# A change to a kernel

A Trainium2 kernel in raw Bass. Each change is traced through the code before it is run; then its result is given, and at the end why.

## The inputs

From the reference program:

~~~python
D_MODEL = 1024
BATCH = 1
SEQ = 512
DEPTH = 2
N_EVEN = (DEPTH + 1) // 2
N_ODD = DEPTH // 2
A_HEADS = 8
HEAD_DIM = 64
A_WIDTH = A_HEADS * HEAD_DIM
ATTN_BLOCK = 128
B_WIDTH = D_MODEL // 2
B_BLOCKS = 8
B_BLOCK_DIM = B_WIDTH // B_BLOCKS
CONV_WIDTH = 4
RG_C = 8.0
IN_AB = 3 * A_WIDTH + A_HEADS + 2 * B_WIDTH
C_WIDTH = 2 * D_MODEL
C_GROUPS = 8
C_GROUP_DIM = C_WIDTH // C_GROUPS
C_CHUNK = 128
MEM_LEN = 256
X_HEADS = 4
X_HEAD_DIM = D_MODEL // X_HEADS
N_GROUPS = 4
EXPERTS_PER_GROUP = 8
N_EXPERTS = N_GROUPS * EXPERTS_PER_GROUP
TOP_K = 2
D_EXPERT = D_MODEL // 2
EPS = 1e-6
kernel_name = "hybrid_fox_rglru_gmlp_hmoe"
~~~

The reference program's inputs, by name, type and shape:

~~~text
x: float32 [1, 512, 1024]
mem: float32 [1, 256, 1024]
norm_mix: float32 [2, 1024]
norm_cross: float32 [2, 1024]
norm_mem: float32 [2, 1024]
norm_ffn: float32 [2, 1024]
ab_w_in: float32 [1, 1024, 2568]
ab_f_bias: float32 [1, 8]
ab_q_gain: float32 [1, 64]
ab_k_gain: float32 [1, 64]
ab_conv_w: float32 [1, 4, 512]
ab_conv_b: float32 [1, 512]
ab_wa: float32 [1, 8, 64, 64]
ab_ba: float32 [1, 512]
ab_wx: float32 [1, 8, 64, 64]
ab_bx: float32 [1, 512]
ab_lambda: float32 [1, 512]
ab_w_out: float32 [1, 1024, 1024]
c_w_in: float32 [1, 1024, 4096]
c_b_in: float32 [1, 4096]
c_v_gain: float32 [1, 2048]
c_w_s: float32 [1, 8, 128, 128]
c_b_s: float32 [1, 8, 128]
c_w_out: float32 [1, 2048, 1024]
x_wq: float32 [2, 1024, 1024]
x_wkv: float32 [2, 1024, 2048]
x_wo: float32 [2, 1024, 1024]
x_q_gain: float32 [2, 256]
x_k_gain: float32 [2, 256]
moe_wg: float32 [2, 1024, 4]
moe_bg: float32 [2, 4]
moe_we: float32 [2, 1024, 32]
moe_be: float32 [2, 32]
moe_w_gate: float32 [2, 32, 1024, 512]
moe_w_up: float32 [2, 32, 1024, 512]
moe_w_down: float32 [2, 32, 512, 1024]
~~~

## The kernel

This version passes the check below. Parts that the changes do not touch are left out, as marked.

~~~python
from contextlib import ExitStack
import concourse.bass as bass
from concourse import mybir
F32 = mybir.dt.float32
F32R = mybir.dt.float32r
U32 = mybir.dt.uint32
I32 = mybir.dt.int32
ACT = mybir.ActivationFunctionType
ALU = mybir.AluOpType
AX = mybir.AxisListType
P = 128
D = 1024
KD = D // P
T = 512
TM = T // P
MEM = 256
MM = MEM // P
LAYERS = 2
EPS = 1e-6
A_HEADS, A_DIM = 8, 64
A_PAIRS = A_HEADS // 2
PT_AT = [0, 512, 896, 1152]
PT_COLS = 1280
X_HEADS, X_DIM = 4, 256
A_W = A_HEADS * A_DIM
B_W = 512
CONV = 4
RG_C = 8.0
C_W = 2048
C_GROUPS, C_DIM = 8, 256
GROUPS, PER_GROUP = 4, 8
EXPERTS = GROUPS * PER_GROUP
FE = 512
KF = FE // P
SLOTS = 64
PASSES = T // SLOTS
BIG = 1e30
PAIRS = EXPERTS // 2
# ... lines 39 to 45 stand in the diff
STAGE = 3
THIN = (KD - 1) * (GROUPS + EXPERTS) + P
STEPS = 4
def dense_plan():
    plan, unit = {}, 0
    for layer in range(LAYERS):
        dense = ([("in", 10), ("out", 4)] if layer % 2 == 0 else [("cin", 16), ("cout", 8)])
        for name, units in dense + [("kv", 6), ("xq", 4), ("kv3", 2), ("xo", 4)]:
            plan[name, layer] = (unit, units)
            unit += units
        plan["moe", layer] = (unit, EXPERTS * 6)
        unit += EXPERTS * 6
    return plan
PLAN = dense_plan()
def ring_plan():
    where, nth, last, prev, loads = {}, {}, {}, {}, [0] * MOE_RING
    for (name, _), (u0, n) in PLAN.items():
        if name == "moe":
            last.pop(RING, None)
            last.pop(RING + 1, None)
        for unit in range(u0, u0 + n):
            s = unit % RING
            if name == "moe":
                s = (unit - u0) % MOE_RING
                s = (u0 + s) % RING if s < RING else s
            loads[s] += 1
            where[unit], nth[unit], prev[unit], last[s] = s, loads[s], last.get(s), unit
    return where, nth, prev
# ... lines 74 to 82 left out
def round_plan():
    names, half = [], {}
    for l in range(LAYERS):
        names += [("nmix", l, m) for m in range(TM)]
        if l % 2 == 0:
# ... lines 88 to 92 left out
            half.update(fox)
            names += [name for name, _ in fox]
            names += [("nmem", l, m) for m in range(MM)] + [("out", l, 1)]
        else:
            names += [("cin", l, c) for c in range(4)] + [("cin", l, c) for c in range(4, 8)]
            names += [("mix", l, c) for c in range(4)] + [("cout", l, 0)]
# ... lines 99 to 103 left out
        half.update({("xq", l, 0): 0, ("xq", l, 1): 1, ("kv", l, 3): 0, ("xo", l, 0): 0, ("xo", l, 1): 1})
# ... lines 105 to 107 left out
    for name in names:
        half.setdefault(name, 1 - last)
        last = half[name]
        nth[name] = used[last]
        used[last] += 1
    return {name: i for i, name in enumerate(names)}, half, nth
# ... lines 114 to 119 left out
NORMS = [(kind, l) for l in range(LAYERS) for kind in ("mix", "mem", "cross", "ffn")]
PACK = {}
PACKED = 0
for _name, _parts, _shape in (("fbias", A_HEADS, (1,)), ("qg", A_DIM, (1,)), ("kg", A_DIM, (1,)),
                              ("convw", P, (4, CONV)), ("convb", P, (4,)), ("bab", P, (4,)), ("bxb", P, (4,)),
                              ("lam", P, (4,)), ("xqg", P, (LAYERS, 2)), ("xkg", P, (LAYERS, 2)),
                              ("gcol", P, (LAYERS, KD)), ("ub", P, (16,)), ("vg", P, (16,)),
                              ("rbias", P, (LAYERS, GROUPS + EXPERTS))):
# ... lines 128 to 132 left out
def program(nc, A, out):
    ctx = ExitStack()
    with ctx:
# ... lines 136 to 151 left out
        def sem(name):
            return ctx.enter_context(nc.semaphore(name))
# ... lines 154 to 166 left out
        before = sb("before", [P, P])
# ... lines 168 to 281 left out
        yh = sb("yh", [P, D], F32R, over="acts", skip=0)
        yl = sb("yl", [P, D], F32R, over="acts", skip=4 * E)
        selT = sb("selT", [P, 2, T], F32R, over="acts", skip=8 * E)
# ... lines 285 to 295 left out
        ps = ctx.enter_context(nc.psum_tensor("ps", [P, 8, 512], F32))
# ... lines 297 to 314 left out
        S = {n: sem(n) for n in (
# ... lines 316 to 319 left out
            "mem_loaded v_pre v_out vbias_loaded bs_loaded v_scaled ws_loaded ws_masked ws_turned wsT_ready gt_ready gt_hi gt_lo "
            "g_sub g_exp e_sub e_exp cnt_ready tab_ready "
            "xn_hi xn_lo tabw_ready oh_ready x_gathered xg_ready sel_done selT_ready slot_w wcol_ready silu_done "
            "h_ready hT_done hT_ready yh_ready y_split mixed y_added"
        ).split()}
        over_full = [sem(f"over_full{l}") for l in range(LAYERS)]
        over_step = [sem(f"over_step{l}") for l in range(LAYERS)]
        chain, achain, pchain = sem("dve_chain"), sem("act_chain"), sem("pool_chain")
        settled = sem("settled")
        block = ctx.enter_context(nc.Block())
# ... lines 330 to 335 left out
        def dense_unit(name, l, u):
            if name == "cout":
                c, half = divmod(u, 2)
                return kcols(A["c_w_out"][0], 256 * c, 256)[:, 8 * half:8 * half + 8], 256
# ... lines 340 to 368 left out
        def after(eng, s, n):
            if not isinstance(n, int) or n > 0:
                eng.wait_ge(s, n)
# ... lines 372 to 392 left out
        def split_hi(act, pos, upto):
            for t in range(pos, upto):
# ... lines 395 to 397 left out
                after(act, w_used, t - STAGE + 1)
                act.activation(wh[:, t % STAGE, :], ring[:, unit % RING, 512 * s:512 * (s + 1)],
                               ACT.Copy).then_inc(wh_ready, 1)
            return max(pos, upto)
        def split_lo(dve, pos, upto):
            for t in range(pos, upto):
                unit, s = unit_of_step(t)
                dve.wait_ge(wh_ready, t + 1)
                dve.tensor_tensor(wl[:, t % STAGE, :], ring[:, unit % RING, 512 * s:512 * (s + 1)],
                                  wh[:, t % STAGE, :].bitcast(F32), ALU.subtract).then_inc(wl_ready, 1)
# ... lines 408 to 415 left out
        N_ITEMS = len(items_x)
# ... lines 417 to 426 left out
        @block.sync
        def _(sp):
            for m in range(TM):
                sp.dma_start(x[:, m, :], x_in[:, m, :]).then_inc(x_loaded[m], 16)
            def free_slot(unit, l):
# ... lines 432 to 438 left out
                elif SLOT[unit] == RING:
                    sp.wait_ge(w_used, STEPS * units_before(unit)[0])
                elif SLOT[unit] == RING + 1:
                    sp.wait_ge(acc_done, PLAIN["nffn", l, TM - 1] + 1)
            for (name, l), (u0, n) in PLAN.items():
# ... lines 444 to 449 left out
                for q in range(PAIRS):
# ... lines 451 to 457 left out
                with sp.If(n > SLOTS):
                    with sp.Fori(1, PASSES) as c:
                        with sp.If(n > c * SLOTS):
                            sp.wait_ge(stage_used, STAGES * PAIRS * (l + 1))
                            with sp.Fori(0, PAIRS) as e:
                                for part, k in enumerate((0, 10, 12)):
                                    sp.wait_ge(over_step[l], c * (OVER * PAIRS) + e * OVER + (1 - OVER * PAIRS + k))
                                    for j in range(4):
                                        src, cols = expert_unit(l, e, 4 * part + j)
                                        sp.dma_start(slot(u0 + j, cols), src).then_inc(over_full[l], 16)
                            sp.wait_ge(over_step[l], c * (OVER * PAIRS) + 1)
# ... lines 469 to 472 left out
        @block.tensor
        def _(pe):
            pe.wait_ge(consts_ready, 1)
            def begin(name):
                after(pe, taken[HALF[name]], NTH[name])
                return 4 * HALF[name]
            def dense(name, l, c, hi, lo, cols=512, flip=False, rows=TM, ready=None, between={}, k0=0):
                b = begin((name, l, c))
                per = 512 // cols
                for s in range(8):
# ... lines 483 to 486 left out
                    for kk in range(per):
# ... lines 488 to 490 left out
                        for m in range(rows):
                            for i, (w, a) in enumerate(((wh, hi), (wl, hi), (wh, lo))):
# ... lines 493 to 514 left out
            def thin(name, l, which):
                b = begin((name, l, 0))
                pe.wait_ge(S["small_lo"], which + 1)
                for k in range(KD):
                    for i, (w, a) in enumerate(((whs, ah), (wls, ah), (whs, al))):
# ... lines 520 to 522 left out
            def fox(l):
# ... lines 524 to 539 left out
                def tops(r):
                    def run():
# ... lines 542 to 546 left out
                        for t, i in enumerate(tiles):
                            for e in range(2):
                                d = slice(e * A_DIM, (e + 1) * A_DIM)
                                pe.matmul(ps[:, b + 2 * t + e, 0:(i + 1) * P], qTr[d, g, i * P:(i + 1) * P],
                                          kTr[d, g, 0:(i + 1) * P], start=True, stop=False)
                        for t, i in enumerate(tiles):
# ... lines 553 to 566 left out
                def scores(u):
# ... lines 568 to 571 left out
                    for e in range(2):
                        d = slice(e * A_DIM, (e + 1) * A_DIM)
# ... lines 574 to 579 left out
                def values(u):
# ... lines 581 to 584 left out
                    for part in range(2):
                        for e in range(2):
                            h = 2 * g + e
                            mm = pe.matmul(ps[e * A_DIM:(e + 1) * A_DIM, fox_out(g) + part, j * P:T],
                                           (v0[:, j, h * A_DIM:(h + 1) * A_DIM], ones[:, 0:A_DIM])[part], fox_pt(g, e, j),
# ... lines 590 to 620 left out
            def gmlp(l):
# ... lines 622 to 626 left out
                pe.wait_ge(S["wsT_ready"], 1)
                for r in range(4):
                    b = begin(("mix", l, r))
# ... lines 630 to 640 left out
            def cross(l):
# ... lines 642 to 657 left out
                t0, h0, q0 = N_ITEMS * l, X_HEADS * l, KD * l
                def turn(j):
                    pe.wait_ge(heads_ready, n0 + 3 + j // 4)
                    if j >= 2:
                        pe.wait_ge(S["q_out"], q0 + (j - 1 if j < 4 else j))
# ... lines 663 to 665 left out
                def scores(n):
                    h, i = items_x[n]
                    if i == 0:
                        pe.wait_ge(S["q_out"], q0 + max(2 * h + 2, 4))
# ... lines 670 to 683 left out
                def values(h):
# ... lines 685 to 687 left out
                    for half in range(2):
                        for j in range(MM):
                            mm = pe.matmul(ps[:, O_BANK + half, :],
                                           xv[:, j, h * X_DIM + half * P:h * X_DIM + (half + 1) * P], ptX[h % 2][:, j, :],
# ... lines 692 to 708 left out
                    if n % 2 and n < 8:
                        turn(4 + n // 2)
                    if n % TM == 0 and n:
                        values(n // TM - 1)
                def heads_out(h):
                    return lambda: pe.wait_ge(S["o_copied"], h0 + h + 1)
                def first():
                    pe.wait_ge(S["p_done"], t0 + N_ITEMS)
                    heads_out(0)()
                dense("xo", l, 0, ah, al, between={0: first, 1: lambda: values(X_HEADS - 1), 2: heads_out(1), 4: heads_out(2),
                                                   6: heads_out(3)})
                dense("xo", l, 1, ah, al)
            def gather(b, bank, block):
                for kk in range(2):
                    k = 2 * block + kk
                    for m in range(TM):
                        for i, a in enumerate((xnh, xnl)):
                            mm = pe.matmul(ps[:, bank, kk * 256:(kk + 1) * 256], a[:, m, k * P:(k + 1) * P],
                                           oh[:, b % 2, m, :], start=(m == 0 and i == 0), stop=(m == TM - 1 and i == 1))
                return mm
            def slot_weights(b, r, w):
                for m in range(TM):
                    mm = pe.matmul(ps[:, UP, 0:4].rearrange("p (e j) -> p e j", j=2), oh[:, b % 2, m, r * P:(r + 1) * P], w(m),
                                   start=(m == 0), stop=(m == TM - 1))
                return mm
            def slots_T(b, r):
                for m in range(TM):
# ... lines 736 to 746 stand in the diff
                    for p in range(2):
                        mm = pe.matmul(ps[p * SLOTS:(p + 1) * SLOTS, bank, :],
                                       xg[:, b % 2, k, r * P + p * SLOTS:r * P + (p + 1) * SLOTS], w(p)[:, k % 4, :],
                                       start=(k == 0), stop=(k == KD - 1))
                return mm
            def hidden_T():
                for k in range(KF):
                    mm = pe.transpose(ps[:, TURN, k * P:(k + 1) * P], hh[:, k * P:(k + 1) * P], ident[:, :])
                return mm
            def down(part, w):
                for k in range(2 * part, 2 * part + 2):
                    for half in range(2):
                        for p in range(2):
                            mm = pe.matmul(ps[p * SLOTS:(p + 1) * SLOTS, Y + half, :],
                                           hT[:, k, p * SLOTS:(p + 1) * SLOTS], w(p)[:, k % 2, 512 * half:512 * (half + 1)],
                                           start=(k == 0), stop=(k == KF - 1))
                return mm
            def experts(l):
                u0 = PLAN["moe", l][0]
                q0, b0 = PAIRS * l, BATCHES * l
                all_taken(pe, ("nmix", l + 1, 0))
                def unit(q, stage, p):
                    return u0 + 2 * STAGES * q + 2 * stage + p
                def loaded(q, stage):
                    for p in range(2):
                        u = unit(q, stage, p)
                        pe.wait_ge(ring_full[SLOT[u]], 16 * NTH_LOAD[u])
                    return lambda p: slot(unit(q, stage, p), 512 if stage < 4 else 1024)
                def do_gather(b, block, bank):
                    if block == 0:
# ... lines 777 to 782 stand in the diff
                        pe.wait_ge(S["tabw_ready"], l + 1)
                    pe.wait_ge(S["oh_ready"], b0 + q // 2 + 1)
                    after(pe, S["h_ready"], q0 + q)
# ... lines 786 to 806 stand in the diff
                        if part == 0:
                            after(pe, S["silu_done"], q0 + q)
                    elif part == 0:
                        after(pe, S["h_ready"], q0 + q)
                        pe.wait_ge(S["wcol_ready"], q0 + q + 1)
                    w = loaded(q, 2 * bank + part)
                    hidden_in(bank, q // 2, q % 2, part, w).then_inc(stage_used, 1)
                def do_down(q, part):
                    if part == 0:
                        pe.wait_ge(S["hT_ready"], q0 + q + 1)
                        after(pe, S["y_added"], 4 * (q0 + q))
                    down(part, loaded(q, 4 + part)).then_inc(stage_used, 1)
                def pair(q):
# ... lines 820 to 837 stand in the diff
                        pe.wait_ge(S["xg_ready"], 4 * b0 + 4)
                        for g in range(C_GROUPS):
                            mm = pe.transpose(ps[:, MIX + g // 4, (g % 4) * P:(g % 4 + 1) * P], wsn[:, g, :], ident[:, :])
                        mm.then_inc(S["ws_turned"], 1)
# ... lines 842 to 847 stand in the diff
                    if q + 1 < PAIRS:
                        do_weights(q + 1)
                        do_slots(q + 1)
                    do_down(q, 0)
# ... lines 852 to 857 stand in the diff
                do_gather(0, 2, MIX + 1)
                for q in range(PAIRS - 1):
                    pair(q)
# ... lines 861 to 870 stand in the diff
                        with pe.If(n > c * SLOTS):
                            with pe.Fori(0, PAIRS) as e:
                                at_ = lambda k: c * (OVER * PAIRS) + e * OVER + (1 - OVER * PAIRS + k)
                                def fetched(part):
                                    pe.wait_ge(over_full[l], c * (192 * PAIRS) + e * 192 + (64 * (part + 1) - 192 * PAIRS))
                                pe.wait_ge(over_step[l], at_(3))
                                for k in range(KD):
                                    for m in range(TM):
                                        for i, a in enumerate((xnh, xnl)):
                                            mm = pe.matmul(ps[:, MIX + k // 4, k % 4 * P:(k % 4 + 1) * P],
                                                           a[:, m, k * P:(k + 1) * P], oh[:, 0, m, 0:P],
                                                           start=(m == 0 and i == 0), stop=(m == TM - 1 and i == 1))
                                mm.then_inc(over_step[l], 1)
                                pe.wait_ge(over_step[l], at_(5))
                                slot_weights(0, 0, lambda m: tew[:, 0:2, m, :])
                                slots_T(0, 0).then_inc(over_step[l], 1)
                                pe.wait_ge(over_step[l], at_(9))
                                fetched(0)
                                hidden_in(GATE, 0, 0, 0, lambda p: slot(u0 + p, 512))
                                hidden_in(GATE, 0, 0, 1, lambda p: slot(u0 + 2 + p, 512)).then_inc(over_step[l], 1)
                                pe.wait_ge(over_step[l], at_(11))
                                fetched(1)
                                hidden_in(UP, 0, 0, 0, lambda p: slot(u0 + p, 512))
                                hidden_in(UP, 0, 0, 1, lambda p: slot(u0 + 2 + p, 512)).then_inc(over_step[l], 1)
                                pe.wait_ge(over_step[l], at_(13))
                                hidden_T().then_inc(over_step[l], 1)
                                pe.wait_ge(over_step[l], at_(15))
# ... lines 898 to 900 left out
                                for m in range(TM):
                                    pe.wait_ge(over_step[l], at_(18 + 2 * m))
                                    mix(0, m, MIX).then_inc(over_step[l], 1)
                            pe.wait_ge(over_step[l], c * (OVER * PAIRS) + 1)
# ... lines 905 to 907 left out
            for l in range(LAYERS):
# ... lines 909 to 932 left out
        @block.scalar
        def _(act):
# ... lines 935 to 949 left out
            def tile_square(src, m, throwaway):
                after(act, squares, nsq[0])
# ... lines 952 to 957 left out
            def x_square_after_experts(l, m):
                act.wait_ge(S["y_added"], TM * (PAIRS * (l + 1) - 1) + m + 1)
                tile_square(x, m, junk)
            def tile_hi(name, dst, m, kts, k0=0):
                b = round_done(act, name)
                src = ps[:, b:b + -(-kts // 4), :].rearrange("p a (k n) -> p (a k) n", n=P)
                act.activation(dst[:, k0:k0 + kts, m * P:(m + 1) * P], src, ACT.Copy).then_inc(hi_ready, 1)
# ... lines 965 to 976 left out
            def head_squares(name, tiles, dim):
                b = round_done(act, name)
                for m in range(tiles):
                    after(act, sq_used, sqs[0] - 1)
# ... lines 981 to 983 left out
            def copy_out(name, dst, tiles, func=ACT.Copy, bias=None):
# ... lines 985 to 990 left out
            def fox(l):
                act.wait_ge(consts_ready, 2)
                act.wait_ge(S["small_loaded0"], 16)
                act.activation(thin_view(whs)[:, :, 0:A_HEADS], wsmall[:, :, 0:A_HEADS], ACT.Copy)\
# ... lines 995 to 1005 left out
                def c_keys():
                    b = round_done(act, ("cT", l, 0))
                    act.activation(ckey[:, :], ps[:, b, 0:TM * A_HEADS], ACT.Copy).then_inc(took(("cT", l, 0)), 1)
                def q_out():
                    b = round_done(act, ("qT", l, 0))
                    for dst in (qTr, qT):
                        for g in range(A_PAIRS):
                            ins = act.activation(dst[:, g, :], ps[:, b + g, :], ACT.Copy, scale=qg[:, :])
                    ins.then_inc(took(("qT", l, 0)), 1)
                    act.wait_ge(S["rows_clear"], 1)
                    act.activation(negcr[0:A_HEADS, :], negc[:, :], ACT.Copy).then_inc(S["c_rows"], 1)
# ... lines 1017 to 1023 left out
                act.activation(negm[0:A_HEADS, :], ps[0:A_HEADS, b, :], ACT.Copy).then_inc(took(("mT", l, 0)), 1)
                split_next()
                copy_out(("in", l, 4), lambda m: gbT[:, m, :], range(4), ACT.Gelu_apprx_tanh)
                for g, (dst, bias) in enumerate(((xbT, bab), (iT, bxb))):
# ... lines 1028 to 1052 left out
                def output_hi(g):
                    act.wait_ge(S["fo_copied"], g + 1)
                    act.activation(ah[:, g, :], ov[:, g % 2, :], ACT.Copy).then_inc(S["fo_hi"], 1)
                def rec_his():
                    act.wait_ge(S["fo_done"], A_PAIRS - 1)
                    for m in range(4):
                        act.wait_ge(S["rec_ready"], m + 1)
                        act.activation(ah[:, 4 + m, :], gbT[:, m, :], ACT.Copy).then_inc(S["rec_hi"], 1)
# ... lines 1061 to 1070 left out
            def gmlp(l):
# ... lines 1072 to 1095 left out
                for kt in range(16):
                    act.wait_ge(S["gt_ready"], kt + 1)
                    act.activation(gh[:, kt, :], gt[:, kt % 2, :], ACT.Copy).then_inc(S["gt_hi"], 1)
# ... lines 1099 to 1101 left out
            def cross(l):
# ... lines 1103 to 1111 left out
                t0, h0, q0 = N_ITEMS * l, X_HEADS * l, KD * l
                def turned(j):
                    act.wait_ge(S["q_turned"], q0 + j + 1)
                    act.activation(xqT[:, j, :], ps[:, Q_BANK[j], :], ACT.Copy, scale=xqg[:, l, j % 2:j % 2 + 1])\
# ... lines 1116 to 1132 left out
                                   accum_out=rsum[:, n:n + 1]).then_inc(S["p_done"], 1)
                def copies(n):
                    h, i = items_x[n]
                    act.wait_ge(S["pt_done"], t0 + n + 1)
                    if h >= 2:
                        act.wait_ge(S["o_done"], h0 + h - 1)
                    act.activation(ptX[h % 2][:, :, i * P:(i + 1) * P],
                                   ps[:, PT_BANK[n % 2], 0:MEM].rearrange("p (j n) -> p j n", n=P),
                                   ACT.Copy).then_inc(S["pt_copied"], 1)
                def output_hi(h):
                    act.wait_ge(S["o_done"], h0 + h + 1)
                    act.activation(ah[:, 2 * h:2 * h + 2, :], ps[:, O_BANK:O_BANK + 2, :], ACT.Copy).then_inc(S["o_hi"], 1)
                for n in range(2):
                    exps(n)
                for n in range(N_ITEMS):
                    if n + 2 < N_ITEMS:
                        exps(n + 2)
                    copies(n)
                    if n % 2 and n < 8:
                        turned(4 + n // 2)
                    if n % TM == 1 and n > 1:
                        output_hi(n // TM - 1)
                output_hi(X_HEADS - 1)
                split(("xo", l), 0)
                split(("xo", l), 1)
            def silu():
                return act.activation(sg[:, :], ps[:, GATE, :], ACT.Silu)
            def hidden_copy():
# ... lines 1161 to 1166 stand in the diff
                    act.activation(xnh[:, m, :], xn[:, m, :], ACT.Copy).then_inc(S["xn_hi"], 1)
                b = round_done(act, ("route", l, 0))
                act.activation(lgT[:, :], ps[0:GROUPS + EXPERTS, b, :], ACT.Copy).then_inc(took(("route", l, 0)), 1)
                act.wait_ge(S["g_sub"], l + 1)
                act.activation(gee[:, :, :], ge[:, :, :], ACT.Exp).then_inc(S["g_exp"], 1)
                act.wait_ge(S["e_sub"], l + 1)
                act.activation(ex[:, :, :], ed[:, :, :], ACT.Exp).then_inc(S["e_exp"], 1)
                def gathered(b, block, bank):
                    act.wait_ge(S["x_gathered"], 4 * (b0 + b) + block + 1)
                    act.activation(xg[:, b % 2, 2 * block:2 * block + 2, :],
                                   ps[:, bank, :].rearrange("p (k n) -> p k n", n=4 * SLOTS), ACT.Copy)\
                       .then_inc(S["xg_ready"], 1)
                def pair(q):
                    b = q // 2
                    more = b + 1 < BATCHES
                    if q == 0:
                        gathered(0, 3, Y + 1)
                    act.wait_ge(stage_used, STAGES * (q0 + q) + 2)
                    after(act, S["h_ready"], q0 + q)
                    silu().then_inc(S["silu_done"], 1)
                    if q == 0 and l + 1 < LAYERS:
                        act.wait_ge(S["ws_turned"], 1)
                        act.activation(wsT[:, :, :], ps[:, MIX:MIX + 2, :].rearrange("p a (g n) -> p (a g) n", n=P),
                                       ACT.Copy).then_inc(S["wsT_ready"], 1)
                    if more:
                        gathered(b + 1, 2 * (q % 2), GATHER)
                    act.wait_ge(S["hT_done"], q0 + q + 1)
                    after(act, stage_used, STAGES * (q0 + q))
# ... lines 1195 to 1201 stand in the diff
                gathered(0, 1, Y)
                gathered(0, 2, MIX + 1)
                for q in range(PAIRS - 1):
                    pair(q)
                act.wait_ge(S["tab_ready"], l + 1)
                n = act.value_load(mosti[0:1, 0:1], min_val=0, max_val=T)
                pair(PAIRS - 1)
                with act.If(n > SLOTS):
                    with act.Fori(1, PASSES) as c:
                        with act.If(n > c * SLOTS):
                            with act.Fori(0, PAIRS) as e:
                                at_ = lambda k: c * (OVER * PAIRS) + e * OVER + (1 - OVER * PAIRS + k)
                                act.wait_ge(over_step[l], at_(4))
                                act.activation(xg[:, 0, :, 0:P],
                                               ps[:, MIX:MIX + 2, :].rearrange("p a (k n) -> p (a k) n", n=P), ACT.Copy)\
                                   .then_inc(over_step[l], 1)
                                act.wait_ge(over_step[l], at_(10))
                                silu().then_inc(over_step[l], 1)
                                act.wait_ge(over_step[l], at_(14))
                                hidden_copy().then_inc(over_step[l], 1)
                                act.wait_ge(over_step[l], at_(16))
                                results_hi().then_inc(over_step[l], 1)
                            act.wait_ge(over_step[l], c * (OVER * PAIRS) + 1)
                            settle(act)
                        act.nop()
                act.nop()
            for l in range(LAYERS):
# ... lines 1229 to 1238 left out
                act.activation(thin_view(whs), wsmall[:, :, :], ACT.Copy).then_inc(S["small_hi"], 1)
                norm("nffn", l, lambda m: x_square(2 * l + 1, m))
                experts(l)
            for m in range(TM):
                act.wait_ge(S["y_added"], TM * (PAIRS * LAYERS - 1) + m + 1)
                act.dma_start(x_out[:, m, :], x[:, m, :]).then_inc(out_stored, 16)
            act.wait_ge(out_stored, 16 * TM)
        @block.vector
        def _(dve):
# ... lines 1248 to 1292 left out
            def tile_lo(name, hi, lo, m, kts):
# ... lines 1294 to 1297 left out
                dve.tensor_tensor(lo[:, 0:kts, m * P:(m + 1) * P], src,
                                  hi[:, 0:kts, m * P:(m + 1) * P].bitcast(F32), ALU.subtract).then_inc(took(name), 1)
# ... lines 1300 to 1331 left out
            def fox(l):
                dve.wait_ge(S["small_hi"], 1)
                dve.tensor_tensor(thin_view(wls)[:, :, 0:A_HEADS], wsmall[:, :, 0:A_HEADS],
                                  thin_view(whs)[:, :, 0:A_HEADS].bitcast(F32), ALU.subtract).then_inc(S["small_lo"], 1)
# ... lines 1336 to 1350 left out
                def f_sums():
                    dve.wait_ge(S["f_ln"], 2)
                    link(dve.tensor_tensor(zf[:, :], zf[:, :], ef[:, :], ALU.subtract))
                    dve.tensor_tensor_scan(negc[:, :], onecol[0:A_HEADS, :].to_broadcast([A_HEADS, T]), zf[:, :], 0.0,
                                           ALU.mult, ALU.subtract).then_inc(S["negc_ready"], 1)
                    link(dve.tensor_tensor(spl[:, :], lam2[:, :], spl[:, :], ALU.subtract))
# ... lines 1357 to 1362 left out
                def maxima(r):
                    g, tiles = TOPS[r]
                    b = round_done(dve, ("top", l, r))
                    for t, i in enumerate(tiles):
# ... lines 1367 to 1424 left out
                def output(g):
                    dve.wait_ge(S["fo_done"], g + 1)
                    after(dve, S["fo_copied"], g)
                    dve.reciprocal(osum[:, :], ps[:, fox_out(g) + 1, :]).then_inc(S["fo_ready"], 1)
                    dve.wait_ge(S["fo_ready"], g + 1)
                    after(dve, S["fo_hi"], g - 1)
                    after(dve, S["fo_lo"], g - 1)
                    dve.tensor_tensor(ov[:, g % 2, :], ps[:, fox_out(g), :], osum[:, :], ALU.mult).then_inc(S["fo_copied"], 1)
                def output_lo(g):
                    dve.wait_ge(S["fo_copied"], g + 1)
                    dve.wait_ge(S["fo_hi"], g + 1)
                    dve.tensor_tensor(al[:, g, :], ov[:, g % 2, :], ah[:, g, :].bitcast(F32),
                                      ALU.subtract).then_inc(S["fo_lo"], 1)
# ... lines 1438 to 1449 left out
                for m in range(4):
                    dve.wait_ge(S["rec_hi"], m + 1)
                    dve.tensor_tensor(al[:, 4 + m, :], gbT[:, m, :], ah[:, 4 + m, :].bitcast(F32),
                                      ALU.subtract).then_inc(S["rec_lo"], 1)
# ... lines 1454 to 1460 left out
            def gmlp(l):
                def v_part(c, m):
                    def run():
# ... lines 1464 to 1467 left out
                        after(dve, S["v_out"], n - 1)
# ... lines 1469 to 1496 left out
                for kt in range(16):
                    name = ("mix", l, kt // 4)
                    b = round_done(dve, name)
                    after(dve, S["gt_lo"], kt - 1)
# ... lines 1501 to 1519 left out
            def cross(l):
# ... lines 1521 to 1554 left out
                def output_lo(h):
                    dve.wait_ge(S["o_hi"], h0 + h + 1)
                    dve.tensor_tensor(al[:, 2 * h:2 * h + 2, :], ps[:, O_BANK:O_BANK + 2, :],
                                      ah[:, 2 * h:2 * h + 2, :].bitcast(F32), ALU.subtract).then_inc(S["o_copied"], 1)
# ... lines 1559 to 1570 left out
            def route(l):
# ... lines 1572 to 1586 left out
                dve.tensor_tensor(ge[:, :, :], lg[:, :, 0:GROUPS], gm8[:, :, 0:1].to_broadcast([P, TM, GROUPS]),
                                  ALU.subtract).then_inc(S["g_sub"], 1)
# ... lines 1589 to 1600 left out
                dve.tensor_tensor(ed[:, :, :], em8[:, :, 1:2], em8[:, :, 0:1], ALU.subtract).then_inc(S["e_sub"], 1)
# ... lines 1602 to 1611 left out
                dve.wait_ge(S["e_exp"], l + 1)
                link(dve.tensor_scalar(w01[:, :, 0:1], ex[:, :, :], 1.0, None, ALU.add))
                link(dve.reciprocal(w01[:, :, 0:1], w01[:, :, 0:1]))
                link(dve.tensor_tensor(w01[:, :, 0:1], w01[:, :, 0:1], gw[:, :, :], ALU.mult))
                link(dve.tensor_tensor(w01[:, :, 1:2], w01[:, :, 0:1], ex[:, :, :], ALU.mult))
                full = [P, TM, EXPERTS]
                link(dve.tensor_tensor(rt1[:, :, :], sel0[:, :, :], w01[:, :, 0:1].to_broadcast(full), ALU.mult))
                link(dve.tensor_tensor(rt2[:, :, :], sel1[:, :, :], w01[:, :, 1:2].to_broadcast(full), ALU.mult))
                tb = lambda j: tab[:, :, :, j].rearrange("p e m -> p m e")
                link(dve.tensor_tensor(tb(1), rt1[:, :, :], rt2[:, :, :], ALU.add))
                b = round_done(dve, ("rank", l, 0))
                link(dve.scalar_tensor_tensor(out=rt1[:, :, :], in0=ps[:, b, 0:TM * EXPERTS].rearrange("p (m e) -> p m e", e=EXPERTS),
                                              scalar=1.0, in1=cnt[:, :, :], op0=ALU.add, op1=ALU.mult))
                link(dve.tensor_scalar(tb(0), rt1[:, :, :], -1.0, None, ALU.add))
                link(dve.tensor_reduce(most[:, :], ps[:, b, TM * EXPERTS:(TM + 1) * EXPERTS], AX.X, ALU.max))
                link(dve.tensor_copy(mosti[:, :], most[:, :]))
                dve.engine_nop().then_inc(took(("rank", l, 0)), 1)
                dve.engine_nop().then_inc(over_step[l], 1)
                dve.engine_nop().then_inc(S["tab_ready"], 1)
            def hidden():
                by_row = lambda v: v.rearrange("p (c k) -> p k c", k=KF)
                return dve.scalar_tensor_tensor(out=hh[:, :].rearrange("p (k c) -> p k c", k=KF), in0=by_row(ps[:, UP, :]),
                                                scalar=wcol[:, 0:1], in1=by_row(sg[:, :]), op0=ALU.mult, op1=ALU.mult)
            def weight_columns():
                return [dve.tensor_reduce(wcol[p * SLOTS:(p + 1) * SLOTS, :],
                                          ps[p * SLOTS:(p + 1) * SLOTS, UP, 2 * p:2 * p + 2], AX.X, ALU.add) for p in range(2)]
            def slots_out(q):
                return dve.tensor_copy(selT[:, q % 2, :], ps[:, SEL, :])
# ... lines 1640 to 1645 stand in the diff
            def xn_los(l):
                all_taken(dve, ("route", l, 0))
                for m in range(TM):
                    dve.wait_ge(S["xn_hi"], TM * l + m + 1)
                    ins = dve.tensor_tensor(xnl[:, m, :], xn[:, m, :], xnh[:, m, :].bitcast(F32), ALU.subtract)
                ins.then_inc(S["xn_lo"], 1)
            def experts(l):
                q0, b0 = PAIRS * l, BATCHES * l
                def columns(b):
                    after(dve, S["sel_done"], q0 + 2 * b - 2)
                    four = [P, TM, 4, SLOTS]
                    dve.tensor_tensor(oh[:, b % 2, :, :].rearrange("p m (e s) -> p m e s", s=SLOTS),
                                      iota[:, :].unsqueeze(1).unsqueeze(1).to_broadcast(four),
                                      tab[:, 4 * b:4 * b + 4, :, 0:1].rearrange("p e m o -> p m e o").to_broadcast(four),
                                      ALU.is_equal).then_inc(S["oh_ready"], 1)
                def info(q):
                    dve.wait_ge(S["slot_w"], q0 + q + 1)
                    weight_columns()[1].then_inc(S["wcol_ready"], 1)
                def slots(q):
                    dve.wait_ge(S["sel_done"], q0 + q + 1)
                    after(dve, S["mixed"], 4 * (q0 + q - 1))
                    slots_out(q).then_inc(S["selT_ready"], 1)
                def do_add(q, m, bank):
                    dve.wait_ge(S["mixed"], 4 * (q0 + q) + m + 1)
                    add(m, bank).then_inc(S["y_added"], 1)
                def hide(q):
                    dve.wait_ge(stage_used, STAGES * (q0 + q) + 4)
                    dve.wait_ge(S["silu_done"], q0 + q + 1)
                    dve.wait_ge(S["wcol_ready"], q0 + q + 1)
# ... lines 1675 to 1694 stand in the diff
                   .then_inc(S["tabw_ready"], 1)
                columns(1)
                for q in range(PAIRS - 1):
# ... lines 1698 to 1705 stand in the diff
                            dve.tensor_scalar(iotac[:, :], iotac[:, :], float(SLOTS), None, ALU.add)
                            dve.drain()
                            with dve.Fori(0, PAIRS) as e:
                                at_ = lambda k: c * (OVER * PAIRS) + e * OVER + (1 - OVER * PAIRS + k)
                                dve.wait_ge(over_step[l], at_(0))
                                dve.tensor_copy(tew[:, :, :, :], tabw[:, bass.ds(e * 2, 2), :, :].bitcast(F32))
                                dve.tensor_copy(te[:, :, :, :], tab[:, bass.ds(e * 2, 2), :, :]).then_inc(over_step[l], 1)
                                dve.wait_ge(over_step[l], at_(1))
                                for p in range(2):
                                    dve.tensor_tensor(oh[:, 0, :, p * SLOTS:(p + 1) * SLOTS],
                                                      iotac[:, :].unsqueeze(1).to_broadcast([P, TM, SLOTS]),
                                                      te[:, p, :, 0:1].to_broadcast([P, TM, SLOTS]), ALU.is_equal)\
                                       .then_inc(over_step[l], 1)
                                dve.wait_ge(over_step[l], at_(6))
                                for ins in weight_columns():
                                    ins.then_inc(over_step[l], 1)
                                slots_out(0).then_inc(over_step[l], 1)
                                dve.wait_ge(over_step[l], at_(12))
                                hidden().then_inc(over_step[l], 1)
                                dve.wait_ge(over_step[l], at_(17))
                                results_lo().then_inc(over_step[l], 1)
                                for m in range(TM):
                                    dve.wait_ge(over_step[l], at_(19 + 2 * m))
                                    add(m, MIX).then_inc(over_step[l], 1)
                            dve.wait_ge(over_step[l], c * (OVER * PAIRS) + 1)
                            settle(dve)
                        dve.nop()
                dve.nop()
                dve.wait_ge(S["y_added"], TM * PAIRS * (l + 1))
            for l in range(LAYERS):
# ... lines 1736 to 1739 left out
                dve.tensor_tensor(thin_view(wls), wsmall[:, :, :], thin_view(whs).bitcast(F32),
                                  ALU.subtract).then_inc(S["small_lo"], 1)
# ... lines 1742 to 1745 left out
        @block.gpsimd
        def _(pool):
# ... lines 1748 to 1757 left out
            load_gain("mix", 0)
# ... lines 1759 to 1795 left out
            for l in range(LAYERS):
# ... lines 1797 to 1818 left out
                if l % 2:
                    for kt in range(16):
                        pool.wait_ge(S["gt_hi"], kt + 1)
                        pool.tensor_tensor(gl[:, kt, :], gt[:, kt % 2, :], gh[:, kt, :].bitcast(F32),
                                           ALU.subtract).then_inc(S["gt_lo"], 1)
# ... lines 1824 to 1835 left out
                if l + 1 < LAYERS:
                    load_gain("mix", l + 1)
# ... lines 1838 to 1844 left out
def layout(inputs):
# ... lines 1846 to 1861 left out
    for name, key in (("xqg", "x_q_gain"), ("xkg", "x_k_gain"), ("gcol", "norm_ffn")):
        put(name, np.concatenate([cols(a[key][l]) for l in range(LAYERS)], axis=1))
# ... lines 1864 to 1866 left out
    for j, key in enumerate(("ab_wa", "ab_wx")):
# ... lines 1868 to 1882 left out
~~~

## The check

Each version is built for the chip and then run in the instruction-level simulator with its race detector on. The run must end, and the outputs must be finite and agree with the reference within bounds. A version can fail by a data race, a semaphore race, a deadlock, NaN or inf, wrong values, a read of memory that it has not written, or a refusal by the build. The simulator fills memory that was never written with NaN and refuses most reads of bytes that still belong to an earlier tile. The race detector takes semaphore waits and drains, with what follows from them, as order. Queue order serves between TensorE's matmuls and transposes, except in the row-tile case below; on another engine it does not order a compute instruction's write after an earlier compute instruction's read, whatever the distance. It also counts as data races, when nothing orders them, two engines on one PSUM bank and 32-partition quadrant, reads included; two matmuls from different row tiles of one tiling mode into one bank and quadrant; and two Pool instructions in which different Q7 cores both read or both write the same 16 partitions, the cores being counted from each operand's start partition. A wait on an engine's compute instruction covers its earlier compute instructions. Most reads of SBUF or PSUM bytes last written under another tensor's name are refused, padding included.

## Change 1, to the kernel above

~~~diff
--- before.py
+++ after.py
@@ -39,7 +39,7 @@
 BATCHES = PAIRS // 2
 STAGES = 6
 OVER = 26
-GATE, UP, TURN, Y, GATHER, MIX, SEL = 0, 1, 2, 3, 5, 6, 6
+GATE, UP, TURN, Y, GATHER, MIX, SEL = 0, 1, 2, 3, 5, 6, 5
 RING = 6
 MOE_RING = 8
 UNIT = 2048
@@ -736,11 +736,14 @@
                     mm = pe.transpose(ps[:, SEL, m * P:(m + 1) * P],
                                       oh[:, b % 2, m, r * P:(r + 1) * P].bitcast(F32), ident[:, :])
                 return mm
+            def mix_half(q, m, bank, half):
+                for i, a in enumerate((yh, yl)):
+                    mm = pe.matmul(ps[:, bank + half, :], selT[:, q % 2, m * P:(m + 1) * P],
+                                   a[:, 512 * half:512 * (half + 1)], start=(i == 0), stop=(i == 1))
+                return mm
             def mix(q, m, bank):
                 for half in range(2):
-                    for i, a in enumerate((yh, yl)):
-                        mm = pe.matmul(ps[:, bank + half, :], selT[:, q % 2, m * P:(m + 1) * P],
-                                       a[:, 512 * half:512 * (half + 1)], start=(i == 0), stop=(i == 1))
+                    mm = mix_half(q, m, bank, half)
                 return mm
             def hidden_in(bank, b, r, part, w):
                 for k in range(4 * part, 4 * part + 4):
@@ -777,6 +780,8 @@
                         pe.wait_ge(S["oh_ready"], b0 + b + 1)
                     if bank == GATHER:
                         after(pe, S["xg_ready"], 4 * (b0 + b) + block)
+                        if block % 2:
+                            pe.wait_ge(S["selT_ready"], q0 + 2 * b + block // 2)
                     gather(b, bank, block).then_inc(S["x_gathered"], 1)
                 def do_weights(q):
                     if q == 0:
@@ -786,21 +791,25 @@
                     slot_weights(q // 2, q % 2, lambda m: tabw[:, 2 * q:2 * q + 2, m, :]).then_inc(S["slot_w"], 1)
                 def do_slots(q):
                     pe.wait_ge(S["oh_ready"], b0 + q // 2 + 1)
-                    after(pe, S["y_added"], 4 * (q0 + q - 1))
-                    if q == 1 and l + 1 < LAYERS:
-                        pe.wait_ge(S["wsT_ready"], 1)
+                    if q and (q - 1) // 2 + 1 < BATCHES:
+                        pe.wait_ge(S["xg_ready"], 4 * (b0 + (q - 1) // 2 + 1) + 2 * ((q - 1) % 2) + 1)
+                    elif q == 0:
+                        pe.wait_ge(S["xg_ready"], 4 * b0 + 1)
                     slots_T(q // 2, q % 2).then_inc(S["sel_done"], 1)
                 def do_mix(q, m, bank):
                     if m == 0:
-                        pe.wait_ge(S["y_split"], q0 + q + 1)
-                        pe.wait_ge(S["selT_ready"], q0 + min(q + 2, PAIRS))
-                    if m >= 2:
-                        pe.wait_ge(S["y_added"], 4 * (q0 + q) + m - 1)
-                    mix(q, m, bank).then_inc(S["mixed"], 1)
-                def do_mix_last(m, bank):
-                    if m == 0:
-                        pe.wait_ge(S["y_split"], q0 + PAIRS)
-                    mix(PAIRS - 1, m, bank).then_inc(S["mixed"], 1)
+                        if q == 0 and l + 1 < LAYERS:
+                            pe.wait_ge(S["wsT_ready"], 1)
+                        pe.wait_ge(S["selT_ready"], q0 + q + 1)
+                        after(pe, S["y_added"], 4 * (q0 + q))
+                        for half in range(2):
+                            pe.wait_ge(S["y_split"], 2 * (q0 + q) + half + 1)
+                            mm = mix_half(q, 0, bank, half)
+                    else:
+                        if m >= 2:
+                            pe.wait_ge(S["y_added"], 4 * (q0 + q) + 4 - m)
+                        mm = mix(q, m, bank)
+                    mm.then_inc(S["mixed"], 1)
                 def do_hidden(q, bank, part):
                     if bank == GATE:
                         pe.wait_ge(S["xg_ready"], 4 * (b0 + q // 2) + 2 * part + 2)
@@ -820,18 +829,12 @@
                     b = q // 2
                     more = b + 1 < BATCHES
                     do_hidden(q, GATE, 0)
-                    if q:
-                        do_mix(q - 1, 0, MIX)
-                        do_mix(q - 1, 1, Y)
-                    else:
+                    if q == 0:
                         do_gather(0, 3, Y + 1)
                         do_slots(0)
                         do_weights(0)
                     do_hidden(q, GATE, 1)
                     do_hidden(q, UP, 0)
-                    if q:
-                        do_mix(q - 1, 2, MIX)
-                        do_mix(q - 1, 3, Y)
                     if q == 0 and l + 1 < LAYERS:
                         pe.wait_ge(S["selT_ready"], q0 + 1)
                         pe.wait_ge(S["ws_masked"], 1)
@@ -842,6 +845,9 @@
                     do_hidden(q, UP, 1)
                     if more:
                         do_gather(b + 1, 2 * (q % 2), GATHER)
+                    if q:
+                        do_mix(q - 1, 2, Y)
+                        do_mix(q - 1, 3, MIX)
                     pe.wait_ge(S["h_ready"], q0 + q + 1)
                     after(pe, S["hT_ready"], q0 + q)
                     hidden_T().then_inc(S["hT_done"], 1)
@@ -852,6 +858,8 @@
                     do_down(q, 1)
                     if more:
                         do_gather(b + 1, 2 * (q % 2) + 1, GATHER)
+                    do_mix(q, 0, MIX)
+                    do_mix(q, 1, Y)
                 pe.wait_ge(S["xn_lo"], l + 1)
                 do_gather(0, 0, GATHER)
                 do_gather(0, 1, Y)
@@ -861,10 +869,8 @@
                 pe.wait_ge(S["tab_ready"], l + 1)
                 n = pe.value_load(mosti[0:1, 0:1], min_val=0, max_val=T)
                 pair(PAIRS - 1)
-                for m, bank in enumerate((MIX, Y, GATE, MIX)):
-                    if m == 3:
-                        pe.wait_ge(S["y_added"], 4 * (q0 + PAIRS - 1) + 1)
-                    do_mix_last(m, bank)
+                do_mix(PAIRS - 1, 2, GATE)
+                do_mix(PAIRS - 1, 3, MIX)
                 pe.wait_ge(S["y_added"], TM * PAIRS * (l + 1))
                 with pe.If(n > SLOTS):
                     with pe.Fori(1, PASSES) as c:
@@ -1161,6 +1167,8 @@
                 return act.activation(hT[:, :, :], ps[:, TURN, :].rearrange("p (k n) -> p k n", n=P), ACT.Copy)
             def results_hi():
                 return act.activation(yh[:, :], ps[:, Y:Y + 2, :].rearrange("p a n -> p (a n)"), ACT.Copy)
+            def result_hi(half):
+                return act.activation(yh[:, 512 * half:512 * (half + 1)], ps[:, Y + half, :], ACT.Copy)
             def experts(l):
                 q0, b0 = PAIRS * l, BATCHES * l
                 for m in range(TM):
@@ -1195,7 +1203,8 @@
                     hidden_copy().then_inc(S["hT_ready"], 1)
                     act.wait_ge(stage_used, STAGES * (q0 + q + 1))
                     after(act, S["mixed"], 4 * (q0 + q))
-                    results_hi().then_inc(S["yh_ready"], 1)
+                    for half in range(2):
+                        result_hi(half).then_inc(S["yh_ready"], 1)
                     if more:
                         gathered(b + 1, 2 * (q % 2) + 1, GATHER)
                 gathered(0, 0, GATHER)
@@ -1640,6 +1649,9 @@
             def results_lo():
                 return dve.tensor_tensor(yl[:, :], ps[:, Y:Y + 2, :].rearrange("p a n -> p (a n)"), yh[:, :].bitcast(F32),
                                          ALU.subtract)
+            def result_lo(half):
+                part = slice(512 * half, 512 * (half + 1))
+                return dve.tensor_tensor(yl[:, part], ps[:, Y + half, :], yh[:, part].bitcast(F32), ALU.subtract)
             def add(m, bank):
                 return dve.tensor_tensor(x[:, m, :], ps[:, bank:bank + 2, :].rearrange("p a n -> p (a n)"), x[:, m, :],
                                          ALU.add)
@@ -1675,20 +1687,23 @@
                     after(dve, S["hT_done"], q0 + q)
                     hidden().then_inc(S["h_ready"], 1)
                 def pair(q):
-                    if q:
-                        for m in range(TM):
-                            do_add(q - 1, m, Y if m % 2 else MIX)
-                    else:
+                    if q == 0:
                         slots(0)
                         info(0)
                     hide(q)
+                    if q:
+                        do_add(q - 1, 2, Y)
+                        do_add(q - 1, 3, MIX)
                     if q + 1 < PAIRS:
                         info(q + 1)
                         slots(q + 1)
                     if q % 2 and q // 2 + 2 < BATCHES:
                         columns(q // 2 + 2)
-                    dve.wait_ge(S["yh_ready"], q0 + q + 1)
-                    results_lo().then_inc(S["y_split"], 1)
+                    for half in range(2):
+                        dve.wait_ge(S["yh_ready"], 2 * (q0 + q) + half + 1)
+                        result_lo(half).then_inc(S["y_split"], 1)
+                    do_add(q, 0, MIX)
+                    do_add(q, 1, Y)
                 columns(0)
                 link(dve.tensor_copy(tabw[:, :, :, 0], tab[:, :, :, 1]))
                 dve.tensor_tensor(tabw[:, :, :, 1], tab[:, :, :, 1], tabw[:, :, :, 0].bitcast(F32), ALU.subtract)\
@@ -1698,8 +1713,8 @@
                     pair(q)
                 n = dve.value_load(mosti[0:1, 0:1], min_val=0, max_val=T)
                 pair(PAIRS - 1)
-                for m, bank in enumerate((MIX, Y, GATE, MIX)):
-                    do_add(PAIRS - 1, m, bank)
+                do_add(PAIRS - 1, 2, GATE)
+                do_add(PAIRS - 1, 3, MIX)
                 with dve.If(n > SLOTS):
                     with dve.Fori(1, PASSES) as c:
                         with dve.If(n > c * SLOTS):
~~~

### Trace

1. Hunks in order.
- SEL moves from bank 6 to bank 5, which is GATHER.
- `mix_half` is split out of `mix`.
- Odd gathers into bank 5 gain a `selT_ready` wait.
- `do_slots` swaps its `y_added` and `wsT_ready` waits for `xg_ready`.
- `do_mix` gets new waits, split by half for m=0, and `do_mix_last` goes.
- PE `pair` issues mixes 0,1 of q at its end, and 2,3 of q-1 before `hidden_T`. The tail uses GATE and MIX.
- ACT `result_hi` and DVE `result_lo` work per 512 columns and raise `yh_ready` and `y_split` twice a pair.
- DVE adds follow the same schedule.

2. Bank 5, first trips. PE order is gather(0,0), slots(0), gather(1,0), slots(1), gather(1,1), then in pair 1 gather(1,2), slots(2), gather(1,3). slots(0) waits `xg_ready` >= 4*b0+1, which is the copy of gather(0,0). Does gather(1,0) overwrite slots(0) before DVE copies it? Its own wait for bank 5 is only `xg_ready` >= 4*(b0+1), and block 0 takes no `selT_ready` wait. For l=0 the wsn block waits `selT_ready`. For l=1 that block is absent, but `do_hidden(0, UP, 0)` comes earlier and has `pe.wait_ge(S["wcol_ready"], q0 + q + 1)`. DVE issues `slots(0)` before `info(0)`, and a wait on an engine's compute instruction covers its earlier compute instructions. The copy is therefore ordered in both layers.

3. Bank 5, general trips. slots(q+1) in pair q waits `4*(b0+q//2+1)+2*(q%2)+1`. For q=0 that is 4b0+5, the copy of gather(1,0); for q=1 it is 4b0+7, the copy of gather(1,2). The odd gather in pair q is called with batch q//2+1, so its `selT_ready` target is q0+2(q//2)+2+q%2 = q0+q+2, exactly slots 0..q+1. The even gather of pair 2 waits 4(b0+2), the copy of gather(1,3). Each change of user is covered.

4. slots(15) has (15-1)//2+1 = 8, not below BATCHES, so it has no `xg_ready` wait of its own. The previous user is gather(7,3) in pair 13. Pair 14's `do_hidden(14, GATE, 1)` waits `xg_ready` >= 4*(b0+7)+4, which is its copy, before slots(15) is issued. The selT copy for slots(14) was already required by gather(7,3).

5. Is selT overwritten while mixes read it? DVE slots(q+1) writes slot (q+1)%2, last read by mixes of q-1. Its wait becomes `mixed` >= 4(q0+q), all four mixes of q-1. PE issues mixes 2 and 3 of q-1 before `hidden_T`, so the count arrives. At q=15 nothing more is written.

6. MIX and Y banks, middle pair q=5, layer 0. mix(5,0,MIX) waits `y_added` >= 20, so add(4,3,MIX) has read banks 6,7. mix(5,1,Y) writes banks 3,4 with no new wait, but PE already waited `y_split` 11 and 12. Those come from DVE reads of banks 3 and 4, which followed ACT's reads through `yh_ready` 11 and 12. mix(5,2,Y) in pair 6 waits `y_added` >= 22, add(5,1,Y) included. mix(5,3,MIX) waits 21, add(5,0,MIX). `do_down(6,0)` then waits 24, so banks 3,4 are free for the new results.

7. Do the split halves collide? ACT reads bank 4 for half 1 while DVE reads bank 3 for half 0, and PE writes bank 6. PSUM page of the Trainium skill: a collision needs the same bank and quadrant, so different banks are clean. mix(q,0) half 0 reads only yh and yl columns 0..511, whose writes `y_split` 2(q0+q)+1 covers. Half 1 waits for the next count. Each half starts its own bank with `start=(i == 0)`.

8. Overwriting yh and yl: ACT waits `mixed` >= 4(q0+q) before `result_hi`. DVE writes yl only after `yh_ready`, which follows that wait. All readers from q-1 are finished. The counts are 32 per layer, and the overflow passes use `over_step`, so layer 1 starts at 32, which matches 2*q0.

9. x accumulation on DVE: add(q,0) reads x[:,0] last written by add(q-1,0). Its `mixed` wait follows a PE instruction that waited `y_added` 4(q0+q), so the earlier write is covered. Tiles 1 to 3 follow by the same chain.

10. First pair special cases. gather(0,2) used bank 7 and gather(0,3) bank 4. The hidden GATE part 1 wait needs `xg_ready` 4b0+4, before down(0,0) or mix(0,0). At l=0 the transposes fill 6,7 and ACT copies them. `do_mix(0,0)` waits `wsT_ready` >= 1 before writing 6. slots(1) now uses bank 5, so the wait removed from it protected a bank that it no longer touches.

11. Does any cycle form? In pair q, after UP part 1, PE reaches mix(q-1,2), which needs adds 0 and 1 of q-1. DVE did them at the end of its own pair q-1, after PE had issued both mixes at the end of PE pair q-1. DVE `hide(q)` needs `stage_used` +4 and silu, both raised before PE's mixes 2,3. Then DVE adds 2,3, and writes selT. PE's even gather needs ACT's preceding odd copy, which follows `result_hi`. ACT's `mixed` wait needs mixes 2,3 of q-1, issued before `hidden_T`. The PE odd gather waits selT from slots(q+1), which DVE issues before its `yh_ready` waits. Every target is raised by earlier work.

12. Tail: mix(15,2,GATE) writes 0,1; their silu and hidden readers precede `h_ready`, which PE waited for. It also waits `y_added` +2. mix(15,3,MIX) waits +1, add(15,0). The adds complete in order 0,1,2,3, so ACT's waits of `TM*(PAIRS*(l+1)-1)+m+1` still name the right tile.

13. Overflow: slots_T now writes bank 5 instead of 6, and `slots_out` follows SEL. ACT's final bank 5 copy was waited earlier, and the step counts still separate each writer and reader. The whole-width `results_hi` and `results_lo` remain defined. Lines 898 to 900 are not printed, but no step number changed.

14. Weighing: no fault follows from the printed lines. The riskiest new access is gather(1,0) over slots(0) in bank 5 at l=1, closed by the `wcol_ready` wait in `do_hidden(0, UP, 0)`. The forecast is a pass, with a small remainder for unseen consumers of the changed counts.

Verdict before the run: it passes the check (chance of passing: 88 in 100).

### Result

The version passed the check. It also gave the right result on a Trainium2 chip.

## Why change 1 passed

A near version failed with a data race:

~~~text
PsumBankConflict: PSUM bank conflict (core 0): PE WRITE(ps) and the earlier DVE READ(ps) both use PSUM bank 5, partitions 0-31, and nothing orders them: the earlier instruction is DVE instruction #434 and engine PE is only synchronized with DVE instructions through #431.
Prior Instruction I-14014 : DVE TensorCopy wait:S[sel_done]>=2 out=[dt.float32r@selT_166_set+512:[[1024, 128], [1, 512]]] in=[dt.float32@ps_set+2560:[[4096, 128], [1, 512]]]  update:S[selT_ready]++1
[cut]
~~~

From that version to this one:

~~~diff
--- before.py
+++ after.py
@@ -782,5 +782,5 @@
                         after(pe, S["xg_ready"], 4 * (b0 + b) + block)
                         if block % 2:
-                            pe.wait_ge(S["selT_ready"], q0 + 2 * b - 1 + block // 2)
+                            pe.wait_ge(S["selT_ready"], q0 + 2 * b + block // 2)
                     gather(b, bank, block).then_inc(S["x_gathered"], 1)
                 def do_weights(q):
~~~

Bank 5 is now both `GATHER` and `SEL`, so a gather there that follows a slot transpose can overwrite it before DVE has copied it. The line that prevents this for odd blocks is `pe.wait_ge(S["selT_ready"], q0 + 2 * b + block // 2)`. In pair 0 PE issues slots(1) into bank 5 and then gather(1,1). With q0 = 0, b = 1 and block 1, the target is 2, so the copy of slots(1) is done.

The near version's `q0 + 2 * b - 1 + block // 2` gives 1, which is only the copy of slots(0). Its message fits that gap. The unordered DVE read of bank 5 is the TensorCopy that waits `S[sel_done]>=2`, writes `selT_166_set+512` and raises `selT_ready`. That is slots(1), #434, while PE knew DVE only through #431. The write is likely gather(1,1), since the message gives no PE instruction id.

In the other direction, `do_slots` waits `xg_ready` for the even gather's ACT copy. gather(1,0) over slots(0) is held by `wcol_ready`, because DVE runs `slots(0)` before `info(0)`.

The rule on one bank and quadrant comes from the message, the stated check and the Trainium skill's page on PSUM.

The trace in hindsight. Step 3 decided it: the target q0+q+2 recounts correctly and is exactly the count that the near version missed by one. Step 2 closes the first even gather through `wcol_ready`, and step 4 closes slots(15) through 4*(b0+7)+4. The counts of step 6 (20, 22, 21, 24) and the 32 per layer of step 8 also recount. Step 13 rests partly on left-out lines in the overflow block; whether the check's inputs enter that block is not shown. The result settles the cycle doubt of step 11 and the unseen consumers named in step 14 for the run made.

To carry over. When a change puts two alternating users into one PSUM bank, compute for the first trips which exact copy each overwrite's wait target covers. A target one too low leaves the latest reader unordered, unless another wait already covers it.
